# A change to a kernel

A Trainium2 kernel in raw Bass. Each change is traced through the code before it is run; then its result is given, and at the end why.

## The inputs

From the reference program:

~~~python
D_MODEL = 1024
BATCH = 1
SEQ = 512
DEPTH = 1
DEC_BATCH = 8
DEC_SEQ = 4
PAST_LEN = 2048
PAGE_SIZE = 128
N_HEADS = 8
N_KV_HEADS = 2
HEAD_DIM = 64
GQA_GROUP = N_HEADS // N_KV_HEADS
D_ATTN = N_HEADS * HEAD_DIM
D_CONV = D_MODEL - D_ATTN
D_MIX = D_ATTN + D_CONV
D_KV = N_KV_HEADS * HEAD_DIM
D_IN = D_ATTN + 2 * D_KV + 3 * D_CONV
CONV_WIDTH = 3
WINDOW = 128
BLOCK = 128
N_META = 16
N_BUCKETS = 32
MAX_DISTANCE = 128
D_FF = 2816
DN_ALPHA = (2 * DEPTH) ** 0.25
DN_BETA = (8 * DEPTH) ** -0.25
LN_EPS = 1e-5
kernel_name = "hymba_swa_shortconv_macaron_deepnorm_step"
_drawn_inputs = setup_inputs
def setup_inputs(seed: int = 0) -> dict:
    key = jax.random.key(seed)
    ks = jax.random.split(key, 16)
    nrm = lambda k, shape: jax.random.normal(k, shape, jnp.float32)
    x_prompt = nrm(ks[0], (BATCH, SEQ, D_MODEL))
    x_sample = nrm(ks[1], (DEC_BATCH, DEC_SEQ, D_MODEL))
    cache_k = nrm(ks[2], (DEPTH, DEC_BATCH, WINDOW, N_KV_HEADS, HEAD_DIM))
    cache_v = nrm(ks[3], (DEPTH, DEC_BATCH, WINDOW, N_KV_HEADS, HEAD_DIM)) * DN_BETA
    state_conv = nrm(ks[4], (DEPTH, DEC_BATCH, CONV_WIDTH - 1, D_CONV)) * DN_BETA
    meta_tokens = nrm(ks[5], (N_META, D_MODEL))
    rel_bias = 0.5 * nrm(ks[6], (N_BUCKETS, N_HEADS))
    col_scale = jnp.concatenate([
        jnp.ones((D_ATTN + D_KV,), jnp.float32),
        jnp.full((D_KV,), DN_BETA, jnp.float32),
        jnp.ones((2 * D_CONV,), jnp.float32),
        jnp.full((D_CONV,), DN_BETA, jnp.float32)])
    w_in = nrm(ks[7], (DEPTH, D_MODEL, D_IN)) * (D_MODEL ** -0.5) * col_scale
    conv_w = nrm(ks[8], (DEPTH, CONV_WIDTH, D_CONV)) * (CONV_WIDTH ** -0.5)
    attn_sink = nrm(ks[9], (DEPTH, N_HEADS))
    w_out = nrm(ks[10], (DEPTH, D_MIX, D_MODEL)) * (D_MIX ** -0.5) * DN_BETA
    ffn_w_gate = nrm(ks[11], (DEPTH, 2, D_MODEL, D_FF)) * (D_MODEL ** -0.5)
    ffn_w_up = nrm(ks[12], (DEPTH, 2, D_MODEL, D_FF)) * (D_MODEL ** -0.5) * DN_BETA
    ffn_w_down = nrm(ks[13], (DEPTH, 2, D_FF, D_MODEL)) * (D_FF ** -0.5) * DN_BETA
    ln_g = 1.0 + 0.02 * nrm(ks[14], (DEPTH, 3, D_MODEL))
    ln_b = 0.02 * nrm(ks[15], (DEPTH, 3, D_MODEL))
    return {"x_prompt": x_prompt, "x_sample": x_sample, "cache_k": cache_k,
            "cache_v": cache_v, "state_conv": state_conv, "meta_tokens": meta_tokens,
            "rel_bias": rel_bias, "w_in": w_in, "conv_w": conv_w, "attn_sink": attn_sink,
            "w_out": w_out, "ffn_w_gate": ffn_w_gate, "ffn_w_up": ffn_w_up,
            "ffn_w_down": ffn_w_down, "ln_g": ln_g, "ln_b": ln_b}
def setup_inputs(seed=0):
    import zlib
    import numpy as np
    out = dict(_drawn_inputs(seed))
    spreads = {}
    factors = {'meta_tokens': 3.589, 'rel_bias': 3.87, 'attn_sink': 8.0}
    for name, (base, spread) in spreads.items():
        noise = np.random.default_rng([zlib.crc32(name.encode()), seed]).standard_normal(out[name].shape)
        drawn = base * np.exp(spread * noise) if base else spread * noise
        out[name] = __import__('jax').numpy.asarray(drawn.astype(out[name].dtype))
    for name, factor in factors.items():
        out[name] = (out[name] * factor).astype(out[name].dtype)
    return out
~~~

## The kernel

This version passes the check below. Parts that the changes do not touch are left out, as marked.

~~~python
from contextlib import ExitStack
import numpy as np
import concourse.bass as bass
from concourse import mybir
from concourse.alu_op_type import AluOpType as ALU
ACT = mybir.ActivationFunctionType
F32 = mybir.dt.float32
F32R = mybir.dt.float32r
AX_X = mybir.AxisListType.X
P = 128
D_MODEL = 1024
SEQ = 512
N_META = 16
# ... lines 14 to 22 left out
WINDOW = 128
N_BUCKETS = 32
MAX_DISTANCE = 128
D_FF = 2816
# ... lines 27 to 30 left out
PROMPT = N_META + SEQ
SAMPLE = DEC_BATCH * DEC_SEQ
TOK = PROMPT + SAMPLE
HALF = TOK // 2
KT = D_MODEL // P
FT = D_FF // P
CT = D_CONV // P
XT = 112
N_XT = TOK // XT
LAST_KEYS = PROMPT - WINDOW
# ... lines 41 to 60 stand in the diff
BLOCKS = ((0, 96), (96, 96), (192, 88), (280, 124), (404, 124))
ITEMS = [(b, g) for b in range(len(BLOCKS)) for g in range(N_KV)] + [("s", 0), ("s", 1)]
# ... lines 63 to 70 left out
        for half in range(2):
# ... lines 72 to 75 left out
Y_TILES = [(0, 16, 96), (0, 112, 112), (0, 224, 56), (1, 280, 56), (1, 336, 112), (1, 448, 112)]
# ... lines 77 to 85 left out
CONV_ORDER = [(WI_ORDER[u][1], half) for u, half in WI_STEPS if WI_ORDER[u][0] == "h"]
BG_ORDER = [(WI_ORDER[u][1], half) for u, half in WI_STEPS if WI_ORDER[u][0] == "bg"]
def free_after(n):
    for f in range(2):
# ... lines 90 to 106 stand in the diff
        is_q = U_WI <= n < U_WO and WI_ORDER[n - U_WI][0] == "q"
        total[n % SLOTS] += 48 if U_WO <= n < U_GU[1] else 32 if is_q else 16
# ... lines 109 to 114 stand in the diff
    exact = N_BUCKETS // 2
    df = np.maximum(d, 1).astype(np.float32)
# ... lines 117 to 122 left out
def build(nc, x_prompt, x_sample, cache_k, cache_v, state_conv, meta_tokens, rel_bias, w_in, conv_w,
# ... lines 124 to 127 left out
    with ctx:
        def sb(name, shape, dt=F32, stack=ctx):
            return stack.enter_context(nc.sbuf_tensor(name, shape, dt))
        def sem(name):
            return ctx.enter_context(nc.semaphore(name))
        x_res = sb("x_res", [P, KT, TOK])
        w_raw = sb("w_raw", [P, SLOTS, KT, P])
        w_hi = sb("w_hi", [P, SLOTS, KT, P], F32R)
# ... lines 136 to 145 left out
        warm = sb("warm", [P, 8])
# ... lines 147 to 203 left out
        acc = [ctx.enter_context(nc.psum_tensor(f"acc{i}", [P, 512], F32)) for i in range(4)]
        aux = [ctx.enter_context(nc.psum_tensor(f"aux{i}", [P, 512], F32)) for i in range(4)]
        bias_dram = nc.dram_tensor("bias_dram", (N_HEADS, QMAX, T_W), F32, kind="Internal").ap()
        weights_in = [sem(f"weights_in{i}") for i in range(SLOTS)]
# ... lines 208 to 215 left out
        hi_ready = sem("hi_ready")
        lo_ready = sem("lo_ready")
        lo_pool = sem("lo_pool")
        steps_done = sem("steps_done")
# ... lines 220 to 229 left out
        res_biased = sem("res_biased")
        silu_done = sem("silu_done")
        h_done = sem("h_done")
        h_hi_done = sem("h_hi_done")
        h_ready = sem("h_ready")
        r_done = sem("r_done")
        sum_done = sem("sum_done")
# ... lines 237 to 285 left out
        def cols(half, late=0):
            return slice(N_META if late and not half else half * HALF, (half + 1) * HALF)
        def width(half, late=0):
# ... lines 289 to 313 left out
        def wo_before(k):
            return max(i for i in range(k) if wo_bank(i) == wo_bank(k))
        LN_PIECES = {(1, 2): range(0, 2), (1, 3): range(2, 4), (2, 0): range(4, 6), (2, 1): range(6, 8)}
        WO_PIECES = {10: range(0, 2), 11: range(2, 4), 12: range(4, 6), 13: range(6, 8)}
        POOL_LO = (*range(4), *range(U_WO + 8, U_GU[1] + 4))
        POOL_TILES = 3
# ... lines 320 to 326 stand in the diff
            return 2 * t + b + 1 if t < 3 else 6 + 3 * b + t - 3 + 1
        def y_units(half, pool):
            return [(3 * half + t, b) for t in range(3) for b in range(2) if (t < 2 and b == 0) == pool]
        def x_bank(part, c):
            return (acc + aux)[c] if part == 0 else aux[c % 4]
# ... lines 332 to 336 left out
        def copy_v_tiles(eng, part):
            eng.wait_ge(vt_done, part + 1)
            for i, (slot, src, t0, w) in enumerate(V_TILES[part]):
                last = nc.scalar.activation(v_tok[0:w, slot, :], aux[2 + i // 4][0:w, (i % 4) * P:(i % 4 + 1) * P], ACT.Copy)
            last.then_inc(vt_copied, 1)
# ... lines 342 to 353 left out
        def _(sp):
            def raw_free(n):
                sp.wait_ge(lo_ready, n - SLOTS + 1)
                if n - SLOTS in POOL_LO:
                    sp.wait_ge(lo_pool, pool_count(n - SLOTS))
            def gate_up(f, i, u):
                n0 = U_GU[f] + u
                w = (w_gate, w_up)[u % 2][0, f].rearrange("(k p) n -> p k n", p=P)
                if not isinstance(i, int):
                    sp.wait_ge(lo_ready, n0 + 4 * i - SLOTS + 1)
                elif n0 + 4 * i >= SLOTS:
                    raw_free(n0 + 4 * i)
                sp.dma_start(w_raw[:, n0 % SLOTS, :, :],
                             w[:, :, bass.ds(2 * P * i + (u // 2) * P, P)]).then_inc(weights_in[n0 % SLOTS], 16)
            def down(f, half, c, d):
                n0 = U_DN[f] + DN_UNITS * half + d
                w = w_down[0, f].rearrange("(k p) n -> p k n", p=P)
                sp.wait_ge(lo_ready, n0 + 4 * c - SLOTS + 1)
                sp.dma_start(w_raw[:, n0 % SLOTS, 0:DN_CUT[d + 1] - DN_CUT[d], :],
                             w[:, DN_CUT[d]:DN_CUT[d + 1], bass.ds(P * c, P)]).then_inc(weights_in[n0 % SLOTS], 16)
            def load_constants():
                for dst, src in ((hot, one_hot), (bias_row, mask_row), (rel_tab, rel_bias),
# ... lines 376 to 379 left out
                    sp.dma_start(dst if isinstance(dst, bass.AP) else dst[:, :], src).then_inc(consts_in, 16)
# ... lines 381 to 384 left out
            def load_tokens(part):
                for t in X_PARTS[part]:
                    first, end = max(t * XT - N_META, 0), min((t + 1) * XT - N_META, SEQ)
                    at = N_META if t == 0 else 0
                    sp.dma_start(x_rows[at:at + end - first, t, :], x_prompt[0, first:end, :]).then_inc(x_in[t], 16)
# ... lines 390 to 394 left out
            def feed_forward(f):
# ... lines 396 to 407 left out
                                 ).then_inc(bias_out, 16)
                with sp.Fori(2, GU_GROUPS) as i:
# ... lines 410 to 416 stand in the diff
                        sp.wait_ge(steps_done, T_DN[1])
                        for row, src in ((g_row, ln_g), (b_row, ln_b)):
# ... lines 419 to 422 left out
            for n, (kind, c) in enumerate(WI_ORDER):
                n += U_WI
                raw_free(n)
                if kind == "q":
                    for g in range(N_KV):
                        at = (GQA * g + c) * HEAD_DIM
                        sp.dma_start(w_raw[:, n % SLOTS, :, g * HEAD_DIM:(g + 1) * HEAD_DIM],
                                     w_in_k[:, :, at:at + HEAD_DIM]).then_inc(weights_in[n % SLOTS], 16)
                else:
                    at = COL0[kind] + c * P
                    sp.dma_start(w_raw[:, n % SLOTS, :, :], w_in_k[:, :, at:at + P]).then_inc(weights_in[n % SLOTS], 16)
                if n == U_WI + 7:
                    sp.wait_ge(steps_done, T_WI)
# ... lines 436 to 482 left out
            for half in range(2):
                d, g = y_units(half, False), y_units(half, True)
                for t, b in d[:2] + g[:1] + d[2:] + g[1:]:
                    _, t0, w = Y_TILES[t]
# ... lines 487 to 489 left out
                    first, end = max(t0, N_META), min(t0 + w, PROMPT)
                    sp.dma_start(y_prompt[0, first - N_META:end - N_META, feats],
                                 y_rows[first - t0:end - t0, t, feats]).then_inc(outputs_out, 16)
                    n_out += 1
                    if t0 + w > PROMPT:
                        sp.dma_start(y_sample.rearrange("b t n -> (b t) n")[:, feats],
                                     y_rows[PROMPT - t0:w, t, feats]).then_inc(outputs_out, 16)
# ... lines 497 to 499 left out
        def _(pe):
            def products(out, slot, ks, rhs_hi, rhs_lo, n, t0=0, ends=(0, KT - 1)):
                for t, k in enumerate(ks, t0):
                    for w, x in ((w_hi, rhs_hi), (w_hi, rhs_lo), (w_lo, rhs_hi)):
                        mm = nc.tensor.matmul(out[:, 0:n], w[:, slot, t, :], x(k),
                                              start=(k == ends[0] and w is w_hi and x is rhs_hi),
                                              stop=(k == ends[1] and w is w_lo))
                return mm
            def unit_split(n):
                pe.wait_ge(lo_ready, n + 1)
# ... lines 510 to 512 left out
                return (lambda k: hi[:, k, cols(half, late)]), (lambda k: lo[:, k, cols(half, late)]), width(half, late)
            def x_operands(half, late):
# ... lines 515 to 522 stand in the diff
                nc.tensor.matmul(aux[0][:, 0:ln_width(L)], mean_of[:, :], x_res[:, KT - 1, ln_cols(L)],
                                 start=False, stop=True).then_inc(mean_done, 1)
            def ln_var(L):
                pe.wait_ge(sq_pool, 3 * (L + 1))
                pe.wait_ge(sq_dve, 3 * (L + 1))
                if L >= 1:
                    pe.wait_ge(std_done, L)
                nc.tensor.matmul(aux[1][:, 0:ln_width(L)], mean_of[:, :], ln_sum[:, L % 2, 0:ln_width(L)], start=True, stop=False)
                nc.tensor.matmul(aux[1][:, 0:ln_width(L)], mean_of[:, :], squares_of(L, 4),
                                 start=False, stop=True).then_inc(var_done, 1)
            def transpose_rows(half, chunks):
# ... lines 534 to 540 stand in the diff
                    if c % 4 == 3:
                        tr.then_inc(rows_t, 1)
            def unit_pair(n, accs, half, x0, run=1, chunks=range(KT)):
                x = x_operands(half, 0)
                for k0 in chunks[::run]:
                    for u in range(2):
# ... lines 547 to 551 left out
                        if k == KT - 1:
                            mm.then_inc(steps_done, 1)
# ... lines 554 to 560 left out
            def gate_up_first(f):
                if f == 0:
                    unit_pair(0, acc[0:2], 0, 0, run=4)
                    tokens(1, range(0, 4))
                    unit_pair(2, acc[2:4], 0, 0, run=4, chunks=range(0, 4))
                    tokens(1, range(4, KT))
                    unit_pair(2, acc[2:4], 0, 0, run=4, chunks=range(4, KT))
                else:
# ... lines 569 to 575 stand in the diff
                            mm = products(acc[v], n % SLOTS, range(k, k + 1), *x_operands(0, f), t0=k)
                            if (v, k) == (0, 1):
                                ln_mean(3)
                            if (v, k) == (2, 0):
                                ln_var(3)
                        mm.then_inc(steps_done, 1)
                for u in (0, 2):
                    pe.wait_ge(silu_done, 44 * f + u // 2 + 1)
                    pe.wait_ge(h_done, 44 * f + u // 2 + 1)
                    unit_pair(U_GU[f] + u, acc[u:u + 2], 1, KT if f == 0 else 2 * KT + KT * 3)
            def gate_up_group(f, i):
                for half in range(2):
                    x = x_operands(half, f)
                    for u in range(4):
                        n0 = U_GU[f] + u
                        if half == 0:
                            pe.wait_ge(lo_ready, n0 + 4 * i + 1)
# ... lines 593 to 647 stand in the diff
                    for c in chunks:
# ... lines 649 to 664 left out
            def wi_step(m):
                u, half = WI_STEPS[m]
                n = U_WI + u
                unit_split(n)
                before = z_before(m)
                if before is not None:
# ... lines 671 to 677 stand in the diff
                    if (m, k) == (0, 2):
                        ln_mean(1)
                    if (m, k) == (2, 0):
                        ln_var(1)
                mm.then_inc(steps_done, 1)
# ... lines 683 to 790 left out
            for k in range(WO_STEPS):
                half, n = k // KT, U_WO + k
                unit_split(n)
                if k % KT == 0:
# ... lines 795 to 801 stand in the diff
                mix = operands(mix_hi, mix_lo, half, 1)
                products(acc[wo_bank(k)], n % SLOTS, range(0, 2), *mix)
                if k == 8:
                    ln_mean(2)
# ... lines 806 to 808 left out
                products(acc[wo_bank(k)], n % SLOTS, range(2, KT), *mix, t0=2).then_inc(steps_done, 1)
# ... lines 810 to 823 left out
        def _(act):
            def weight_hi(n):
                tiles = tiles_of(n)
                act.wait_ge(weights_in[n % SLOTS], ARRIVED[n])
                if n >= SLOTS:
                    act.wait_ge(steps_done, free_after(n - SLOTS))
                nc.scalar.activation(w_hi[:, n % SLOTS, 0:tiles, :], w_raw[:, n % SLOTS, 0:tiles, :],
                                     ACT.Copy).then_inc(hi_ready, 1)
            def gate_up_hi(f, i, u):
                n0 = U_GU[f] + 4 + u
                act.wait_ge(weights_in[n0 % SLOTS], ARRIVED[n0] + 16 * i)
                act.wait_ge(steps_done, free_after(n0 - SLOTS) + 8 * i)
                nc.scalar.activation(w_hi[:, n0 % SLOTS, :, :], w_raw[:, n0 % SLOTS, :, :],
                                     ACT.Copy).then_inc(hi_ready, 1)
# ... lines 838 to 863 left out
            def ln_square(L, chunks=range(KT)):
                for c in chunks:
                    act.wait_ge(centered, KT * L + c + 1)
                    if c < 4 and 3 * L + c // 2:
                        act.wait_ge(sq_pool, 3 * L + c // 2)
                    nc.scalar.activation(squares_of(L, c), x_res[:, c, ln_cols(L)], ACT.Square).then_inc(squared, 1)
            def sqrt_table(L):
                nc.scalar.activation(warm[:, L:L + 1], eps[:, :], ACT.Sqrt)
            def ln_std(L):
                act.wait_ge(var_done, L + 1)
                if L >= 1:
                    act.wait_ge(scaled, KT * L)
                nc.scalar.activation(rstd[:, 0:ln_width(L)], aux[1][:, 0:ln_width(L)], ACT.Sqrt, bias=eps[:, :]).then_inc(std_done, 1)
            def ln_hi(L, chunks):
                for c in chunks:
                    act.wait_ge(scaled, 8 * L + c + 1)
                    b = B0 + 8 * (L // 2) + c
                    nc.scalar.activation(x_hi[:, c, ln_cols(L)], x_res[:, c, ln_cols(L)], ACT.Identity,
                                         bias=coef[:, b:b + 1]).then_inc(x_hi_done, 1)
            def rows_std(t):
                w = Y_TILES[t][2]
                act.wait_ge(mv_done, t + 1)
                nc.scalar.activation(row_std[0:w, t:t + 1], row_mv[0:w, t, 1:2], ACT.Sqrt, bias=eps[0:w, :]
                                     ).then_inc(row_std_done, 1)
            def rows_norm(t, b):
                w = Y_TILES[t][2]
                act.wait_ge(row_shift_done, t + 1)
                act.wait_ge(rows_t, rows_count(t, b))
# ... lines 892 to 928 stand in the diff
                    sqrt_table(3)
                    ln_std(3)
                    silu(f, 0, 0, 0)
                    ln_hi(3, range(0, 4))
                    silu(f, 0, 0, 1)
                    ln_hi(3, range(4, KT))
# ... lines 935 to 943 left out
            def token_copy(part, c):
                cs = x_cols(part)
                act.wait_ge(xt_done, KT * part + c + 1)
                nc.scalar.activation(x_res[:, c, cs], x_bank(part, c)[:, 0:cs.stop - cs.start], ACT.Copy).then_inc(x0_act, 1)
            def token_hi(part, c):
                cs = x_cols(part)
                act.wait_ge((x0_dve, x0_act)[c % 2], (KT * part + c) // 2 + 1)
                nc.scalar.activation(x_hi[:, c, cs], x_res[:, c, cs], ACT.Copy).then_inc(x_hi_done, 1)
# ... lines 952 to 1098 left out
        def _(dve):
            def weight_lo(n, i=0):
                tiles = tiles_of(n)
                if n in POOL_LO:
                    tiles -= POOL_TILES
                dve.wait_ge(hi_ready, n + 1 + SLOTS * i)
                nc.vector.tensor_tensor(w_lo[:, n % SLOTS, 0:tiles, :], w_raw[:, n % SLOTS, 0:tiles, :],
                                        w_hi[:, n % SLOTS, 0:tiles, :].bitcast(F32), ALU.subtract).then_inc(lo_ready, 1)
            def hidden(f, i, half, ab, first=False):
                m0 = 44 * f + 2 * half + ab
                dve.wait_ge(silu_done, m0 + 1 + 4 * i)
                dve.wait_ge(steps_done, T_GU[f] + 4 * half + 2 * ab + 2 + 8 * i)
                if m0 >= 2 or not first:
                    dve.wait_ge(h_hi_done, m0 - 1 + 4 * i)
                    dve.wait_ge(h_ready, m0 - 1 + 4 * i)
                w = width(half, f)
                nc.vector.scalar_tensor_tensor(h_f32[:, ab, 0:w], silu_g[:, ab, 0:w], 0.5, acc[2 * ab + 1][:, 0:w],
                                               ALU.mult, ALU.mult).then_inc(h_done, 1)
            def hidden_lo(f, i, half, ab):
# ... lines 1118 to 1120 left out
                nc.vector.tensor_tensor(h_lo[:, at, cols(half, f)], h_f32[:, ab:ab + 1, 0:width(half, f)],
                                        h_hi[:, at, cols(half, f)].bitcast(F32), ALU.subtract).then_inc(h_ready, 1)
# ... lines 1123 to 1137 left out
            def residual(L, c, bank, step, first=False, last=False):
                half = L % 2
                dve.wait_ge(steps_done, step)
                x = x_res[:, bass.ds(c, 1), ln_cols(L)]
                a = acc[bank][:, 0:ln_width(L)].unsqueeze(1)
                s = ln_sum[:, half:half + 1, 0:ln_width(L)]
# ... lines 1144 to 1156 stand in the diff
                for c in chunks:
                    x = x_res[:, c, ln_cols(L)]
                    nc.vector.tensor_tensor(x, x, aux[0][:, 0:ln_width(L)], ALU.subtract).then_inc(centered, 1)
            def ln_sum_squares(L):
                s = squares_of(L, 4)
                for c in range(5, KT):
                    dve.wait_ge(squared, KT * L + c + 1)
                    if c >= 6:
                        dve.wait_ge(sq_dve, 3 * L + c - 5)
                    nc.vector.tensor_tensor(s, s, squares_of(L, c), ALU.add).then_inc(sq_dve, 1)
            def ln_rstd(L):
                dve.wait_ge(std_done, L + 1)
                nc.vector.reciprocal(rstd[:, 0:ln_width(L)], rstd[:, 0:ln_width(L)]).then_inc(rstd_done, 1)
                dve.wait_ge(rstd_done, L + 1)
# ... lines 1171 to 1183 left out
            def ln_apply(L, chunks):
                for c in chunks:
                    ln_scale(L, [c])
                    if L < 4 and c > chunks[0]:
                        ln_lo(L, [c - 1])
                if L < 4:
                    ln_lo(L, [chunks[-1]])
            def rows_stats(t, b):
                w = Y_TILES[t][2]
                dve.wait_ge(rows_t, rows_count(t, b))
                nc.vector.bn_stats(row_stats[0:w, t, b, :], y_bank(t, b)[0:w, :]).then_inc(stats_done, 1)
                if b:
                    dve.wait_ge(stats_done, rows_count(t, b))
                    nc.vector.bn_aggr(row_mv[0:w, t, :], row_stats[0:w, t, :, :].rearrange("p b s -> p (b s)")
                                      ).then_inc(mv_done, 1)
            def rows_rstd(t):
                w = Y_TILES[t][2]
                dve.wait_ge(row_std_done, t + 1)
                nc.vector.reciprocal(row_rstd[0:w, t:t + 1], row_std[0:w, t:t + 1]).then_inc(row_rstd_done, 1)
                dve.wait_ge(row_rstd_done, t + 1)
                dve.wait_ge(mv_done, t + 1)
                nc.vector.scalar_tensor_tensor(row_shift[0:w, t:t + 1], row_mv[0:w, t, 0:1], -1.0, row_rstd[0:w, t:t + 1],
                                               ALU.mult, ALU.mult).then_inc(row_shift_done, 1)
            def rows_gain(half, i):
                t, b = y_units(half, False)[i]
                w, feats = Y_TILES[t][2], slice(512 * b, 512 * b + 512)
                dve.wait_ge(norm_rows_in, 32)
                dve.wait_ge(mv_done, t + 1)
                nc.vector.scalar_tensor_tensor(y_rows[0:w, t, feats], y_bank(t, b)[0:w, :], row_mv[0:w, t, 0:1],
                                               g_row[0:w, feats], ALU.subtract, ALU.mult).then_inc(rows_gained, 1)
            def rows_out(half, i):
                units = y_units(half, False)
                t, b = units[i]
                w, feats = Y_TILES[t][2], slice(512 * b, 512 * b + 512)
                dve.wait_ge(rows_gained, len(units) * half + i + 1)
                dve.wait_ge(row_rstd_done, t + 1)
# ... lines 1220 to 1273 stand in the diff
                dve.wait_ge(params_t, 2)
                nc.vector.tensor_tensor(bias_row[:, :], bias_row[:, :], aux[1][0:N_HEADS, 0:T_W], ALU.add
                                        ).then_inc(table_ready, 1)
            def feed_forward(f):
                if f == 1:
                    ln_center(3)
# ... lines 1280 to 1289 left out
                with dve.Fori(1, GU_GROUPS - 1) as i:
                    gate_up_group(f, i, lambda u: weight_lo(U_GU[f] + 4 + u, i))
                gate_up_group(f, GU_GROUPS - 1, lambda u: weight_lo(U_DN[f] + u))
# ... lines 1293 to 1298 stand in the diff
                nc.vector.tensor_copy(x_res[:, c, cs], x_bank(part, c)[:, 0:cs.stop - cs.start]).then_inc(x0_dve, 1)
            def token_lo(part, c):
# ... lines 1301 to 1329 left out
            def conv_input(m):
                u, half = WI_STEPS[m]
                c = WI_ORDER[u][1]
                dve.wait_ge(steps_done, T_WI + m + 1)
# ... lines 1334 to 1337 left out
                if half == 0:
                    last = nc.vector.tensor_tensor(u_p[:, c, 2:2 + HALF], cg, src[:, 0:HALF], ALU.mult)
                else:
                    n = PROMPT - HALF
                    nc.vector.tensor_tensor(u_p[:, c, 2 + HALF:2 + PROMPT], cg[:, 0:n], src[:, 0:n], ALU.mult)
                    last = nc.vector.tensor_tensor(
# ... lines 1344 to 1360 left out
            def mask_and_max(a):
# ... lines 1362 to 1376 left out
                else:
                    q0, nq = BLOCKS[b]
                    first = WINDOW - min(WINDOW, q0)
                    for i in range(2):
                        s = aux[i][0:rows, :].rearrange("p (h s) -> p h s", h=2)[:, :, 0:span]
                        last = nc.vector.scalar_tensor_tensor(
# ... lines 1383 to 1393 left out
            def denominators(a):
# ... lines 1395 to 1401 left out
                for h in range(heads):
                    p = probs[0:rows, a % 3, h, 0:span]
                    last = nc.vector.tensor_scalar(p, p, r_den[0:rows, a % 3, h:h + 1], None, ALU.mult)
# ... lines 1405 to 1437 left out
            for m in range(len(WI_STEPS)):
# ... lines 1439 to 1446 left out
                if m == AB - 1:
                    dve.wait_ge(z_act, z_count(AB - 1, "act"))
                    dve.wait_ge(zero_done, 2)
                    for kv in range(N_KV):
                        rows = slice(kv * HEAD_DIM, (kv + 1) * HEAD_DIM)
                        for h in range(GQA):
                            dst = q_diag[rows, :, :].rearrange("p j (b g t) -> p (j b) g t", b=4, t=DEC_SEQ)[:, :, GQA * kv + h]
                            last = nc.vector.tensor_copy(
# ... lines 1455 to 1458 left out
            for k in range(WO_STEPS):
# ... lines 1460 to 1462 left out
                if k % KT == 0:
                    dve.wait_ge(res_biased, KT * (1 + k // KT))
# ... lines 1465 to 1491 left out
        def _(pool):
            def residual_shift(L):
                for c in range(KT):
                    pool.wait_ge(x_ready, KT * (2 + L) + c + 1)
                    b = B0 + 8 * (L // 2) + c
                    x = x_res[:, c, ln_cols(L)]
# ... lines 1498 to 1510 stand in the diff
                nc.gpsimd.tensor_tensor(w_lo[:, n % SLOTS, KT - POOL_TILES:KT, :], w_raw[:, n % SLOTS, KT - POOL_TILES:KT, :],
                                        w_hi[:, n % SLOTS, KT - POOL_TILES:KT, :].bitcast(F32), ALU.subtract
                                        ).then_inc(lo_pool, 1)
            def ln_sum_squares(L):
                s = ln_sum[:, L % 2, 0:ln_width(L)]
                for c in range(1, 4):
                    pool.wait_ge(squared, KT * L + c + 1)
                    if c >= 2:
                        pool.wait_ge(sq_pool, 3 * L + c - 1)
                    nc.gpsimd.tensor_tensor(s, squares_of(L, 0) if c == 1 else s, squares_of(L, c), ALU.add
                                            ).then_inc(sq_pool, 1)
            def convolve(e):
# ... lines 1523 to 1529 left out
                for j in range(3):
                    w = C0 + CT * j + c
                    at = half * HALF + j
                    last = nc.gpsimd.tensor_scalar(taps[:, j, 0:n], u_p[:, c, at:at + n], coef[:, w:w + 1], None, ALU.mult)
                    if half:
                        last = nc.gpsimd.tensor_scalar(
                            taps[:, j, n:HALF].rearrange("p (b t) -> p b t", b=DEC_BATCH),
                            u_s[:, c, :, j:j + DEC_SEQ], coef[:, w:w + 1], None, ALU.mult)
                last.then_inc(taps_done, 1)
# ... lines 1539 to 1593 left out
~~~

## The check

Each version is built for the chip and then run in the instruction-level simulator with its race detector on. The run must end, and the outputs must be finite and agree with the reference within bounds. A version can fail by a data race, a semaphore race, a deadlock, NaN or inf, wrong values, a read of memory that it has not written, or a refusal by the build. The simulator fills memory that was never written with NaN and refuses most reads of bytes that still belong to an earlier tile. The race detector takes semaphore waits and drains, with what follows from them, as order. Queue order serves between TensorE's matmuls and transposes, except in the row-tile case below; on another engine it does not order a compute instruction's write after an earlier compute instruction's read, whatever the distance. It also counts as data races, when nothing orders them, two engines on one PSUM bank and 32-partition quadrant, reads included; two matmuls from different row tiles of one tiling mode into one bank and quadrant; and two Pool instructions in which different Q7 cores both read or both write the same 16 partitions, the cores being counted from each operand's start partition. A wait on an engine's compute instruction covers its earlier compute instructions. Most reads of SBUF or PSUM bytes last written under another tensor's name are refused, padding included.

## Change 1, to the kernel above

~~~diff
--- before.py
+++ after.py
@@ -41,20 +41,22 @@
 SLOTS = 4
 GU_UNITS = 2 * FT
 DN_CUT = (0, 6, 12, 17, 22)
-DN_UNITS = 4 * KT
+DN_SHARED = 4
+DN_UNITS = 4 * (KT + KT - DN_SHARED)
+DN_STEPS = 8 * KT
 WI_ORDER = (("k", 0), ("v", 0), ("q", 0), ("q", 1), ("q", 2), ("q", 3),
             ("cg", 0), ("h", 0), ("cg", 1), ("h", 1), ("bg", 0), ("bg", 1),
             ("cg", 2), ("h", 2), ("cg", 3), ("h", 3), ("bg", 2), ("bg", 3))
 WI_GROUPS = (4, 2, 4, 4, 4)
-U_GU = (0, GU_UNITS + 2 * DN_UNITS + len(WI_ORDER) + 2 * KT)
+U_GU = (0, GU_UNITS + DN_UNITS + len(WI_ORDER) + 2 * KT)
 U_DN = (U_GU[0] + GU_UNITS, U_GU[1] + GU_UNITS)
-U_WI = U_DN[0] + 2 * DN_UNITS
+U_WI = U_DN[0] + DN_UNITS
 U_WO = U_WI + len(WI_ORDER)
-U_END = U_DN[1] + 2 * DN_UNITS
+U_END = U_DN[1] + DN_UNITS
 GU_GROUPS = FT // 2
-T_GU = (0, 2 * GU_UNITS + 2 * DN_UNITS + 2 * len(WI_ORDER) + 2 * KT)
+T_GU = (0, 2 * GU_UNITS + DN_STEPS + 2 * len(WI_ORDER) + 2 * KT)
 T_DN = (T_GU[0] + 2 * GU_UNITS, T_GU[1] + 2 * GU_UNITS)
-T_WI = T_DN[0] + 2 * DN_UNITS
+T_WI = T_DN[0] + DN_STEPS
 T_WO = T_WI + 2 * len(WI_ORDER)
 COL0 = {"q": 0, "k": D_ATTN, "v": D_ATTN + D_KV, "bg": D_ATTN + 2 * D_KV,
         "cg": D_ATTN + 2 * D_KV + D_CONV, "h": D_ATTN + 2 * D_KV + 2 * D_CONV}
@@ -90,17 +92,27 @@
         if U_GU[f] <= n < U_GU[f] + GU_UNITS:
             i, u = divmod(n - U_GU[f], 4)
             return T_GU[f] + 8 * i + 4 + u + 1
-        if U_DN[f] <= n < U_DN[f] + 2 * DN_UNITS:
-            return T_DN[f] + n - U_DN[f] + 1
+        if U_DN[f] <= n < U_DN[f] + DN_UNITS:
+            m = n - U_DN[f]
+            return T_DN[f] + (2 * m + 2 if m < 4 * DN_SHARED else 4 * DN_SHARED + m + 1)
     if n < U_WO:
         return T_WI + WI_STEPS.index((n - U_WI, 1)) + 1
     return T_WO + n - U_WO + 1
 def tiles_of(n):
     for f in range(2):
-        if U_DN[f] <= n < U_DN[f] + 2 * DN_UNITS:
+        if U_DN[f] <= n < U_DN[f] + DN_UNITS:
             d = (n - U_DN[f]) % 4
             return DN_CUT[d + 1] - DN_CUT[d]
     return KT
+def r_count(L, c):
+    if L in (2, 3):
+        return R_FREE + KT * L + c + 1
+    half = L % 2
+    return R_FREE + KT * (L - half) + 1 + (2 * c + half if c < DN_SHARED else DN_SHARED + c + half * (KT - DN_SHARED))
+def sum_count(L, c):
+    if L >= 2:
+        return (KT - 1) * L + c + 1
+    return 1 + (2 * c + L if c < DN_SHARED else DN_SHARED + c + L * (KT - 1 - DN_SHARED))
 def arrived_values():
     total, out = [0] * SLOTS, []
     for n in range(U_END):
@@ -109,6 +121,7 @@
         out.append(total[n % SLOTS])
     return out
 ARRIVED = arrived_values()
+R_FREE = 4
 def bias_constants():
     d = 2 * WINDOW - 1 - np.arange(T_W)
     valid = (d >= 0) & (d <= WINDOW)
@@ -320,7 +333,6 @@
         def pool_count(n):
             return POOL_LO.index(n) + 1
         POOL_SUMS = (2, 3)
-        L0, R0 = 7, 8
         def y_bank(t, b):
             return (aux + acc[2:4])[2 * (t % 3) + b]
         def rows_count(t, b):
@@ -410,7 +422,7 @@
                     for u in range(4):
                         gate_up(f, i, u)
                 for half in range(2):
-                    with sp.Fori(0, KT) as c:
+                    with sp.Fori(DN_SHARED if half else 0, KT) as c:
                         for d in range(4):
                             down(f, half, c, d)
                     if f == 1 and half == 0:
@@ -515,8 +527,8 @@
                 return operands(x_hi, x_lo, half, late)
             def ln_mean(L):
                 half = L % 2
-                pe.wait_ge(sum_done, L0 * (L + 1))
-                pe.wait_ge(r_done, R0 * (L + 1))
+                pe.wait_ge(sum_done, sum_count(L, KT - 2))
+                pe.wait_ge(r_done, r_count(L, KT - 1))
                 if L >= 1:
                     pe.wait_ge(centered, KT * L)
                 nc.tensor.matmul(aux[0][:, 0:ln_width(L)], mean_of[:, :], ln_sum[:, half, 0:ln_width(L)], start=True, stop=False)
@@ -534,7 +546,7 @@
                 order = ([(t, c) for t in range(3) for c in range(KT)] if half == 0 else
                          [(t, c) for c in chunks for t in range(3, 6)])
                 for t, c in order:
-                    pe.wait_ge(r_done, R0 * (4 + half) + c + 1)
+                    pe.wait_ge(r_done, r_count(4 + half, c))
                     _, t0, w = Y_TILES[t]
                     tr = nc.tensor.transpose(y_bank(t, c // 4)[0:w, (c % 4) * P:(c % 4 + 1) * P],
                                              x_res[:, c, t0:t0 + w], ident[:, :])
@@ -569,7 +581,7 @@
                     for v in range(4):
                         n = U_GU[f] + v
                         unit_split(n)
-                        pe.wait_ge(r_done, 3 * R0 + KT - 3 + v)
+                        pe.wait_ge(r_done, r_count(3, KT - 4 + v))
                         for k in range(KT):
                             if v == 0:
                                 pe.wait_ge(x_ready, 4 * KT + k + 1)
@@ -593,55 +605,52 @@
                         m0 = 44 * f + 2 * half + u // 2
                         pe.wait_ge((silu_done, h_done)[u % 2], m0 + 4 * i - 1)
                         products(acc[u], n0 % SLOTS, range(KT), *x).then_inc(steps_done, 1)
-            def down_chunk(f, half, c, c2, loop):
+            def down_unit(f, half, bank, d, n, more=0):
+                pe.wait_ge(lo_ready, n + 1 + more)
                 h = operands(h_hi, h_lo, half, f)
-                for d in range(4):
-                    n0 = U_DN[f] + DN_UNITS * half + d
-                    pe.wait_ge(lo_ready, n0 + 4 * c + 1)
-                    if d == 0 and (loop or half == 1 or c2 != c):
-                        pe.wait_ge(r_done, 32 * f + 8 * half + c - 1)
-                    products(acc[c2], n0 % SLOTS, range(DN_CUT[d], DN_CUT[d + 1]), *h,
-                             ends=(0, FT - 1)).then_inc(steps_done, 1)
-                    if f == 0 and half == 1 and not loop and c == 0 and d == 0:
-                        ln_mean(0)
-                    if f == 0 and half == 1 and not loop and c == 1 and d == 1:
-                        ln_var(0)
-                    if f == 1 and half == 1 and isinstance(c, int):
-                        if (c, d) == (0, 1):
+                products(acc[bank], n % SLOTS, range(DN_CUT[d], DN_CUT[d + 1]), *h,
+                         ends=(0, FT - 1)).then_inc(steps_done, 1)
+            def down(f):
+                pe.wait_ge(h_ready, 44 * f + 40)
+                pe.wait_ge(silu_done, 44 * f + 43)
+                pe.wait_ge(h_done, 44 * f + 43)
+                r0 = R_FREE + 4 * KT * f
+                with pe.Fori(0, DN_SHARED // 2) as i:
+                    for c2 in range(2):
+                        for d in range(4):
+                            for half in range(2):
+                                if d == 0:
+                                    pe.wait_ge(r_done, r0 - 4 + 2 * c2 + half + 1 + 4 * i)
+                                if d == 3:
+                                    pe.wait_ge(h_ready, 44 * f + 42 + 2 * half)
+                                down_unit(f, half, 2 * c2 + half, d, U_DN[f] + 4 * c2 + d, 8 * i)
+                with pe.Fori(0, (KT - DN_SHARED) // 2) as i:
+                    for c2 in range(2):
+                        pe.wait_ge(r_done, r0 + 2 * DN_SHARED + c2 - 1 + 2 * i)
+                        for d in range(4):
+                            down_unit(f, 0, c2, d, U_DN[f] + 4 * (DN_SHARED + c2) + d, 8 * i)
+                for c in range(DN_SHARED, KT):
+                    pe.wait_ge(r_done, r_count(4 * f + 1, c) - 2)
+                    for d in range(4):
+                        down_unit(f, 1, c % 2, d, U_DN[f] + 4 * (KT - DN_SHARED + c) + d)
+                        e = (c - DN_SHARED, d)
+                        if f == 0 and e == (0, 0):
+                            ln_mean(0)
+                        if f == 0 and e == (1, 1):
+                            ln_var(0)
+                        if f == 1 and e == (0, 1):
                             transpose_rows(0, range(KT))
-                        if (c, d) == (KT - 2, 1):
+                        if f == 1 and e == (3, 1):
                             pe.wait_ge(rows_gained, len(y_units(0, False)))
                             pe.wait_ge(rows_normed, len(y_units(0, True)))
-                            transpose_rows(1, range(0, KT - 2))
-                        if (c, d) == (KT - 1, 1):
-                            transpose_rows(1, range(KT - 2, KT - 1))
+                            transpose_rows(1, range(0, KT - 1))
             def feed_forward(f):
                 gate_up_first(f)
                 if f == 0:
                     parameters()
                 with pe.Fori(1, GU_GROUPS) as i:
                     gate_up_group(f, i)
-                pe.wait_ge(h_ready, 44 * f + 42)
-                pe.wait_ge(silu_done, 44 * f + 43)
-                pe.wait_ge(h_done, 44 * f + 43)
-                for c in range(2):
-                    down_chunk(f, 0, c, c, loop=False)
-                with pe.Fori(1, KT // 2) as i:
-                    for c2 in range(2):
-                        down_chunk(f, 0, 2 * i + c2, c2, loop=True)
-                pe.wait_ge(h_ready, 44 * f + 44)
-                for c in range(2):
-                    down_chunk(f, 1, c, c, loop=False)
-                if f == 0:
-                    with pe.Fori(1, KT // 2) as i:
-                        for c2 in range(2):
-                            down_chunk(f, 1, 2 * i + c2, c2, loop=True)
-                else:
-                    with pe.Fori(1, KT // 2 - 1) as i:
-                        for c2 in range(2):
-                            down_chunk(f, 1, 2 * i + c2, c2, loop=True)
-                    for c in range(KT - 2, KT):
-                        down_chunk(f, 1, c, c % 2, loop=True)
+                down(f)
             def tokens(part, chunks):
                 for i, t in enumerate(X_PARTS[part]):
                     pe.wait_ge(x_in[t], 16 * X_DMAS[t])
@@ -671,7 +680,7 @@
                     who = z_reader(before)
                     pe.wait_ge(z_act if who == "act" else z_dve, z_count(before, who))
                 if m < 4:
-                    pe.wait_ge(r_done, R0 + KT - (m == 0))
+                    pe.wait_ge(r_done, r_count(1, KT - 1 - (m == 0)))
                 x = x_operands(half, 0)
                 for k in range(KT):
                     mm = products(acc[z_bank(m)], n % SLOTS, range(k, k + 1), *x, t0=k)
@@ -795,7 +804,7 @@
                     pe.wait_ge(gated_lo, 6 + 2 * half)
                     pe.wait_ge(att_lo, (ITEMS_H0, len(ITEMS))[half])
                 if k >= 3 and k != 11:
-                    pe.wait_ge(r_done, 2 * R0 + wo_before(k) + 1)
+                    pe.wait_ge(r_done, r_count(2, wo_before(k)))
                 elif k == 0:
                     pe.wait_ge(z_dve, z_count(len(WI_STEPS) - 1, "dve"))
                     pe.wait_ge(z_act, z_count(len(WI_STEPS) - 1, "act"))
@@ -892,37 +901,34 @@
                 nc.scalar.activation(y_rows[0:w, t, 512 * b:512 * b + 512], y_bank(t, b)[0:w, :], ACT.Identity,
                                      scale=row_rstd[0:w, t:t + 1], bias=row_shift[0:w, t:t + 1]).then_inc(rows_normed, 1)
             def down(f):
-                for half in range(2):
-                    n0 = U_DN[f] + DN_UNITS * half
-                    if half == 0:
-                        with act.Fori(0, KT) as c:
-                            for d in range(4):
-                                n = n0 + 4 + d
-                                act.wait_ge(weights_in[n % SLOTS], ARRIVED[n] + 16 * c)
-                                act.wait_ge(steps_done, free_after(n - SLOTS) + 4 * c)
-                                nc.scalar.activation(w_hi[:, n % SLOTS, 0:tiles_of(n), :],
-                                                     w_raw[:, n % SLOTS, 0:tiles_of(n), :], ACT.Copy).then_inc(hi_ready, 1)
-                    else:
-                        for c in range(KT):
-                            for d in range(4):
-                                n = n0 + 4 * (c + 1) + d
-                                if n < U_END:
-                                    weight_hi(n)
-                                if f == 1:
-                                    if (c, d) == (1, 3):
-                                        for t in range(3):
-                                            rows_std(t)
-                                    if c == 2 and d < 2:
-                                        rows_norm(*y_units(0, True)[d])
-                                    continue
-                                if (c, d) in ((0, 1), (0, 2)):
-                                    ln_square(0, range(4 * d - 4, 4 * d))
-                                if (c, d) == (0, 3):
-                                    sqrt_table(0)
-                                if (c, d) == (1, 1):
-                                    ln_std(0)
-                                if (c, d) in LN_PIECES:
-                                    ln_hi(0, LN_PIECES[c, d])
+                for n0, steps, chunks in ((U_DN[f] + 4, 8, DN_SHARED), (U_DN[f] + 4 * DN_SHARED + 4, 4, KT - DN_SHARED)):
+                    with act.Fori(0, chunks) as c:
+                        for d in range(4):
+                            n = n0 + d
+                            act.wait_ge(weights_in[n % SLOTS], ARRIVED[n] + 16 * c)
+                            act.wait_ge(steps_done, free_after(n - SLOTS) + steps * c)
+                            nc.scalar.activation(w_hi[:, n % SLOTS, 0:tiles_of(n), :],
+                                                 w_raw[:, n % SLOTS, 0:tiles_of(n), :], ACT.Copy).then_inc(hi_ready, 1)
+                for c in range(KT - DN_SHARED):
+                    for d in range(4):
+                        n = U_DN[f] + 4 * (KT + c + 1) + d
+                        if n < U_END:
+                            weight_hi(n)
+                        if f == 1:
+                            if (c, d) == (1, 3):
+                                for t in range(3):
+                                    rows_std(t)
+                            if c == 2 and d < 2:
+                                rows_norm(*y_units(0, True)[d])
+                            continue
+                        if (c, d) in ((0, 1), (0, 2)):
+                            ln_square(0, range(4 * d - 4, 4 * d))
+                        if (c, d) == (0, 3):
+                            sqrt_table(0)
+                        if (c, d) == (1, 1):
+                            ln_std(0)
+                        if (c, d) in LN_PIECES:
+                            ln_hi(0, LN_PIECES[c, d])
             def feed_forward(f):
                 if f == 1:
                     ln_square(3)
@@ -1144,13 +1150,13 @@
                 nc.vector.scalar_tensor_tensor(x, x, ALPHA, a, ALU.mult, ALU.add).then_inc(r_done, 1)
                 if last or L in POOL_SUMS or L >= 4:
                     return
-                dve.wait_ge(r_done, R0 * L + c + 1)
+                dve.wait_ge(r_done, r_count(L, c))
                 if first:
                     if L >= 2:
                         dve.wait_ge(var_done, L - 1)
                     nc.vector.tensor_copy(s, x).then_inc(sum_done, 1)
                 else:
-                    dve.wait_ge(sum_done, L0 * L + c)
+                    dve.wait_ge(sum_done, sum_count(L, c - 1))
                     nc.vector.tensor_tensor(s, s, x, ALU.add).then_inc(sum_done, 1)
             def ln_center(L, chunks=range(KT)):
                 dve.wait_ge(mean_done, L + 1)
@@ -1220,54 +1226,53 @@
                 nc.vector.scalar_tensor_tensor(y_rows[0:w, t, feats], y_rows[0:w, t, feats], row_rstd[0:w, t:t + 1],
                                                b_row[0:w, feats], ALU.mult, ALU.add).then_inc(y_dve, 1)
             def down(f):
-                for half in range(2):
-                    n0 = U_DN[f] + DN_UNITS * half
-                    L, t0 = 4 * f + half, T_DN[f] + DN_UNITS * half + 4
-                    if f:
-                        dve.wait_ge(res_biased, KT * (3 + half))
-                    if half == 0:
-                        def chunk(c, c2, i=0, **ends):
-                            for d in range(3):
-                                weight_lo(n0 + 4 + 4 * c2 + d, 2 * i)
-                            residual(L, c, c2 % 2, t0 + 4 * c2 + 8 * i, **ends)
-                            weight_lo(n0 + 4 + 4 * c2 + 3, 2 * i)
-                        chunk(0, 0, first=True)
-                        chunk(1, 1)
-                        with dve.Fori(1, KT // 2 - 1) as i:
-                            chunk(2 * i, 0, i)
-                            chunk(2 * i + 1, 1, i)
-                        chunk(KT - 2, KT - 2)
-                        chunk(KT - 1, KT - 1, last=True)
-                    else:
-                        for c in range(KT):
-                            for d in range(4):
-                                n = n0 + 4 * (c + 1) + d
-                                if d == 3:
-                                    residual(L, c, c % 2, t0 + 4 * c, first=c == 0, last=c == KT - 1)
-                                if n < U_END:
-                                    weight_lo(n)
-                                if f == 1:
-                                    if c == 1 and d < 3:
-                                        rows_stats(d, 0)
-                                        rows_stats(d, 1)
-                                    if (c, d) == (1, 3):
-                                        for t in range(3):
-                                            rows_rstd(t)
-                                    if c == 2:
-                                        rows_gain(0, d)
-                                    if c == 3:
-                                        rows_out(0, d)
-                                    if c == KT - 1 and d < 3:
-                                        rows_stats(3 + d, 0)
-                                    continue
-                                if (c, d) == (0, 0):
-                                    ln_center(0)
-                                if (c, d) == (0, 3):
-                                    ln_sum_squares(0)
-                                if (c, d) == (1, 1):
-                                    ln_rstd(0)
-                                if (c, d) in LN_PIECES:
-                                    ln_apply(0, LN_PIECES[c, d])
+                n0, t0 = U_DN[f], T_DN[f]
+                if f:
+                    dve.wait_ge(res_biased, 4 * KT)
+                for c in range(DN_SHARED):
+                    for d in range(4):
+                        if d == 3:
+                            for half in range(2):
+                                residual(4 * f + half, c, 2 * (c % 2) + half, t0 + 8 * c + 7 + half, first=c == 0)
+                        weight_lo(n0 + 4 * (c + 1) + d)
+                t0 += 8 * DN_SHARED
+                for c in range(DN_SHARED, KT):
+                    for d in range(4):
+                        if d == 3:
+                            residual(4 * f, c, c % 2, t0 + 4 * (c - DN_SHARED) + 4, last=c == KT - 1)
+                        weight_lo(n0 + 4 * (c + 1) + d)
+                t0 += 4 * (KT - DN_SHARED)
+                for c in range(KT - DN_SHARED):
+                    for d in range(4):
+                        n = n0 + 4 * (KT + c + 1) + d
+                        if d == 3:
+                            residual(4 * f + 1, DN_SHARED + c, c % 2, t0 + 4 * c + 4, last=DN_SHARED + c == KT - 1)
+                        if n < U_END:
+                            weight_lo(n)
+                        if f == 1:
+                            if c == 1 and d < 3:
+                                rows_stats(d, 0)
+                                rows_stats(d, 1)
+                            if (c, d) == (1, 3):
+                                for t in range(3):
+                                    rows_rstd(t)
+                            if c == 2:
+                                rows_gain(0, d)
+                            if c == 3 and d < 2:
+                                rows_out(0, 2 * d)
+                                rows_out(0, 2 * d + 1)
+                            if (c, d) == (3, 2):
+                                for t in range(3, 6):
+                                    rows_stats(t, 0)
+                            continue
+                        if (c, d) == (0, 0):
+                            ln_center(0)
+                        if (c, d) == (0, 3):
+                            ln_sum_squares(0)
+                        if (c, d) == (1, 1):
+                            ln_rstd(0)
+                        if (c, d) in LN_PIECES:
+                            ln_apply(0, LN_PIECES[c, d])
             def parameters():
                 dve.wait_ge(params_t, 1)
                 nc.vector.tensor_copy(coef[:, 0:60], aux[0][:, 0:60]).then_inc(coef_ready, 1)
@@ -1293,6 +1298,7 @@
                 down(f)
             nc.vector.memset(mean_of[:, :], 1.0 / D_MODEL).then_inc(memset_done, 1)
             nc.vector.memset(eps[:, :], LN_EPS).then_inc(memset_done, 1)
+            nc.vector.memset(warm[:, 0:1], 0.0).then_inc(r_done, R_FREE)
             def token_copy(part, c):
                 cs = x_cols(part)
                 dve.wait_ge(xt_done, KT * part + c + 1)
@@ -1498,13 +1504,13 @@
                     nc.gpsimd.tensor_scalar(x, x, coef[:, b:b + 1], None, ALU.add).then_inc(res_biased, 1)
             def residual_sum(L, c):
                 s = ln_sum[:, L % 2, 0:ln_width(L)]
-                pool.wait_ge(r_done, R0 * L + c + 1)
+                pool.wait_ge(r_done, r_count(L, c))
                 if c == 1:
                     pool.wait_ge(var_done, L - 1)
                     nc.gpsimd.tensor_tensor(s, x_res[:, 0, ln_cols(L)], x_res[:, 1, ln_cols(L)], ALU.add
                                             ).then_inc(sum_done, 2)
                 else:
-                    pool.wait_ge(sum_done, L0 * L + c)
+                    pool.wait_ge(sum_done, sum_count(L, c - 1))
                     nc.gpsimd.tensor_tensor(s, s, x_res[:, c, ln_cols(L)], ALU.add).then_inc(sum_done, 1)
             def weight_lo(n):
                 pool.wait_ge(hi_ready, n + 1)
~~~

### Trace

1. The hunks, in order.
 - Constants: `DN_SHARED = 4`, `DN_UNITS = 4 * (KT + KT - DN_SHARED)`, `DN_STEPS = 8 * KT`; `U_*` and `T_*` rebased.
 - Helpers: `free_after`, `tiles_of`, new `r_count` and `sum_count`, `R_FREE = 4`.
 - `L0, R0` removed.
 - SP: only the loop start, `sp.Fori(DN_SHARED if half else 0, KT)`.
 - PE: `ln_mean`, `transpose_rows` and `gate_up_first` waits; `down_chunk` replaced by `down_unit` and `down`, with `acc[0..3]`.
 - PE later: waits on `r_done` in the `wi` and `wo` steps.
 - ACT `down`: two loops of `w_hi`, then a tail.
 - DVE: `residual` counts, `down`, and a memset of `warm[:, 0:1]` adding 4 to `r_done`.
 - Pool: `residual_sum` counts.

2. Numbering. KT is 8 and FT is 22, so `GU_UNITS` is 44. `DN_UNITS` was 32, one half. It is now 4*(8+4) = 48, both halves: 16 shared units, 16 for half 0 alone and 16 for half 1 alone. U_DN[0] = 44, U_WI = 92, and the slot of a unit is n % 4 with every base of the down section a multiple of 4. Steps: DN_STEPS = 64, so T_DN[0] = 88 and T_WI = 152. The shared part makes 32 steps and each remainder 16, total 64, which agrees. `free_after` gives T_DN + 2m + 2 for m < 16 and T_DN + 16 + m + 1 after that; m = 16 gives T_DN + 33, the first step past the shared 32. This is consistent.

3. PSUM banks in the shared loop, f = 0. Does the first chunk overwrite gate/up results still being read? Banks 0 and 1 start after `silu_done` and `h_done` reach 43, which cover the last half-1 readers of acc[0] and acc[1]. Banks 2 and 3 start at chunk 1, after d == 3 of half 1 waited for `h_ready` at 44, so the last hidden units are finished. The wait at i = 0 is r_done >= 1, 2, 3, 4, met by the memset's increment of 4. At i = 1, chunk 2 half 0 waits for 5, the first residual on bank 0. That question closes with `2 * c2 + half + 1 + 4 * i`.

4. The half-0 remainder: chunk 4 on bank 0 waits for r_done >= 4 + 8 - 1 = 11; bank 0's last reader is chunk 2 half 0, count 9, and bank 1's is count 10. Chunk 6 waits for 13, and chunk 4's residual is 4 + 8 + 1 = 13. Half 1, chunk 4 waits for r_count(1, 4) - 2 = 17 - 2 = 15, chunk 6 of half 0 on the same bank. These hold.

5. Hidden operands. Units d = 0, 1, 2 read tiles 0 to 16; `h_ready` at 40 covers groups 0 to 9, tiles 0 to 19. Unit d = 3 reads tiles 17 to 21 after 42 for half 0 and 44 for half 1. Closed by `pe.wait_ge(h_ready, 44 * f + 42 + 2 * half)`.

6. SP's weight loads. The diff changes the loop that calls `down(f, half, c, d)`, but not the body, which still reads `n0 = U_DN[f] + DN_UNITS * half + d` and `sp.wait_ge(lo_ready, n0 + 4 * c - SLOTS + 1)`. Does the new value of `DN_UNITS` suit it? For half 0 the term vanishes: c = 0, d = 0 waits for lo_ready >= 44 - 3 = 41; c = 3 for 53; c = 7, d = 3 for 47 + 28 - 3 = 72. All of those are reachable, as DVE finishes earlier units.

7. For half 1 the first trip is c = 4, d = 0. n0 = 44 + 48 = 92, so SP waits for lo_ready >= 92 + 16 - 3 = 105. The unit that PE and ACT expect there is `U_DN[f] + 4 * (KT - DN_SHARED + c) + d` = 44 + 4*8 = 76, whose slot needs only lo_ready >= 73. The wait is 32 counts too high. The last trip, c = 7, d = 3, would ask for 95 + 28 - 3 = 120.

8. Can `lo_ready` reach 105 some other way? DVE's `weight_lo` adds one per unit, after `dve.wait_ge(hi_ready, n + 1 + SLOTS * i)`. ACT adds `hi_ready` for a unit only after `act.wait_ge(weights_in[n % SLOTS], ARRIVED[n] + 16 * c)`. SP has loaded units 0 to 75 when it meets the wait. In ACT's second loop, n0 = 44 + 16 + 4 = 64; its trip c = 3, d = 0 is unit 76, whose load has not been issued. ACT stops there, with hi_ready at most 76.

9. DVE in its second loop reaches c = 7, d = 0 and calls `weight_lo(44 + 32)`, which waits for hi_ready >= 77. So lo_ready stops at 76, below 105. PE completes the half-0 chunks it can: chunk 7 waits for r_done >= 4 + 8 + 1 - 1 + 2 = 14, chunk 5's residual, which DVE has made. PE then starts half 1 and needs r_done >= 15 and, in `down_unit`, lo_ready >= 77; the second never comes. SP waits on DVE, DVE on ACT, ACT on SP's load.

10. Could another queue issue those loads? The printed `down` in SP is the one that fills `w_raw` for down units, and the loop that calls it is SP's. Gate/up units of f = 1 and the `WI_ORDER` loads follow later in SP's program. The sequencer of SP sits at the wait, so none of them goes out.

11. Remaining places, briefly. The memset writes `warm[:, 0:1]`, which `sqrt_table(0)` later writes on ACT. ACT has by then waited on `steps_done` values that PE reached after `r_done` waits, and those follow the memset, so the two writes are ordered. `r_count(2, 0)` = 4 + 16 + 1 = 21 follows the 16 residuals of L = 0 and 1 plus the 4. `sum_count(1, 6)` = 1 + 4 + 6 + 3 = 14, the 14 sums of two layers of seven, so `ln_mean` waits for the full count. The `residual` body and `ln_mean` use the same functions.

12. Forecast. The slot bookkeeping of PE, ACT and DVE agrees, and the new bank reuse is covered by `r_done`. SP's half-1 wait uses a constant whose meaning changed, and it asks in the first feed-forward for 105 of a semaphore that stops at 76. This holds on every schedule and precedes any output. The run should end in a deadlock, with no earlier race found in the printed lines.

Verdict before the run: it deadlocks (chance of passing: 3 in 100).

### Result

The version deadlocked.

~~~text
DeadlockException: Deadlock detected!
simulate(): machine quiescent with 53 timeline(s) still parked — deadlock:
  core 0 I-1611: parked on SemWait { wait: SyncWait { sync_type: semaphore, id: 117, ant_name: Some("lo_ready"), wait_mode: sem_ge_imm, wait_value: Some(77), wait_reg: None }, receive_overhead_ns: 29 }
  core 0 I-1628: parked on Device
~~~

## Trying a fix

Steps 7 to 9 found it: the message's `lo_ready` wait for 77 is PE's for unit 76, whose load stays behind SP's wait for 105. Half 1 must start 4 * (KT - DN_SHARED) units on, not `DN_UNITS`; no other printed line keeps the old offset.

~~~diff
--- before.py
+++ after.py
@@ -379,5 +379,5 @@
                              w[:, :, bass.ds(2 * P * i + (u // 2) * P, P)]).then_inc(weights_in[n0 % SLOTS], 16)
             def down(f, half, c, d):
-                n0 = U_DN[f] + DN_UNITS * half + d
+                n0 = U_DN[f] + 4 * (KT - DN_SHARED) * half + d
                 w = w_down[0, f].rearrange("(k p) n -> p k n", p=P)
                 sp.wait_ge(lo_ready, n0 + 4 * c - SLOTS + 1)
~~~

For half 1, c = 4 the unit becomes 44 + 16 + 16 = 76 and SP waits for 73; c = 7, d = 3 gives unit 91, the last before `U_WI`. Slots stay d, and each slot gets 8 + 4 loads, as `ARRIVED` counts. The counts of `r_done` and `sum_done` also add up. The risk is a fault that the deadlock hid, in the later half-1 tail or in left-out lines that use `warm` or `r_done`. Chance of passing: 85 in 100.

The patched version passed the check.

The run confirms that half 1 now loads under its own unit numbers, and it shows no second fault; the patched version was not run on a chip. The patch is a cure and gives up nothing of the change. "Slots stay d" is false for the second feed-forward: `U_DN[1]` is 170, so the slot there is (2 + d) % 4. The try's `4 * (KT - DN_SHARED)` is the offset of `n0` alone: the first trip has c = 4, so half 1 itself starts 32 units past `U_DN[f]`.

## Why change 1 failed

The case is decided by code arithmetic: the engine that loads a unit and the engines that use it count the same units, and SP can wait only for a count that the units already loaded can reach. SP's line in `down` was sound before the change, because `DN_UNITS` was then one half's 32 units and half 1 began at c = 0. A chip would hang too: the Trainium skill's page "Debugging Trainium Hangs" lists unsatisfiable semaphore waits as a cause.

The trace in hindsight. The trace's forecast was right. Steps 6 to 9 decided it, and their numbers recount.

Step 2 is false in "every base of the down section a multiple of 4": U_GU[1] = 44 + 48 + 18 + 16 = 126, so U_DN[1] = 170, which leaves 2. It did no harm, since each engine takes its slot by `% SLOTS`.

The patched version changes only SP's line and passes, so the bank and `r_done` reasoning of steps 3 and 4 and the `warm` ordering of step 11 are borne out by the simulator's check. Step 10 rested partly on left-out SP lines.

To carry over. When a change gives a constant a new meaning, such as a per-half unit count becoming a count for both halves, check every remaining use on every engine, the unchanged loader included, and recompute its first wait.
